# A change to a kernel

A Trainium2 kernel in raw Bass. Each change is traced through the code before it is run; then its result is given, and at the end why.

## The inputs

From the reference program:

~~~python
D_MODEL = 1024
BATCH = 1
SEQ = 256
DEPTH = 2
CHUNK = 64
Q_BLOCK = 128
N_MIXERS = 2
DIFF_HEADS = 8
DIFF_HEAD_DIM = D_MODEL // (2 * DIFF_HEADS)
SB_HEADS = 16
SB_HEAD_DIM = D_MODEL // SB_HEADS
N_GROUPS = 4
EXPERTS_PER_GROUP = 8
N_EXPERTS = N_GROUPS * EXPERTS_PER_GROUP
TOP_K = 2
EXPERT_HIDDEN = D_MODEL // 2
MOE_BLOCK = 128
RMS_EPS = 1e-6
SUBLN_EPS = 1e-5
CTX_LEN = 256
GRID_W = 64
F_GROUPS = 4
F_GROUP_DIM = D_MODEL // 16
F_WIDTH = F_GROUPS * F_GROUP_DIM
G_HEADS = 4
G_HEAD_DIM = D_MODEL // 16
G_WIDTH = G_HEADS * G_HEAD_DIM
CHUNK_2 = 128
A_HEADS = 8
A_NOPE = D_MODEL // 16
A_ROPE = D_MODEL // 32
A_V = D_MODEL // 16
A_QK = A_NOPE + A_ROPE
A_WIDTH = A_HEADS * A_V
Q_LORA = D_MODEL // 4
KV_LORA = D_MODEL // 8
MIX_WIDTH = F_WIDTH + G_WIDTH + A_WIDTH
IN_WIDTH = 2 * F_WIDTH + 3 * G_WIDTH + Q_LORA + KV_LORA + A_ROPE + A_WIDTH
ROPE_BASE = 10000.0
EPS = 1e-6
_drawn_inputs = setup_inputs
def setup_inputs(seed=0):
    out = dict(first_inputs(seed))
    for name, value in second_inputs(seed + 1).items():
        if name != "x":
            out[name + "_2"] = value
    return out
def setup_inputs(seed=0):
    import zlib
    import numpy as np
    out = dict(_drawn_inputs(seed))
    spreads = {}
    factors = {'norm1_g': 4.693,
     'norm2_g': 3.53,
     'diff_lambda_k1': 8.0,
     'diff_lambda_q2': 8.0,
     'diff_subln_g': 5.337,
     'router_group_b': 7.454,
     'router_expert_b': 5.4,
     'final_norm_g': 2.733,
     'ctx_2': 6.105,
     'b_mod_2': 6.091,
     'norm_g_2': 7.726,
     'g_ln_g_2': 8.0,
     'g_bs_2': 8.0,
     'q_a_g_2': 8.0,
     'w_uq_2': 2.834,
     'kv_a_g_2': 8.0,
     'q_norm_g_2': 8.0,
     'k_norm_g_2': 8.0}
    for name, (base, spread) in spreads.items():
        noise = np.random.default_rng([zlib.crc32(name.encode()), seed]).standard_normal(out[name].shape)
        drawn = base * np.exp(spread * noise) if base else spread * noise
        out[name] = __import__('jax').numpy.asarray(drawn.astype(out[name].dtype))
    for name, factor in factors.items():
        out[name] = (out[name] * factor).astype(out[name].dtype)
    return out
~~~

## The kernel

This version passes the check below. Parts that the changes do not touch are left out, as marked.

~~~python
from contextlib import ExitStack
import concourse.bass as bass
import numpy as np
from concourse import mybir
F32 = mybir.dt.float32
I32 = mybir.dt.int32
ALU = mybir.AluOpType
ACT = mybir.ActivationFunctionType
AX = mybir.AxisListType
P = 128
D = 1024
S = 256
TT = S // P
KT = D // P
HEADS_D = 8
HEADS_S = 16
HD = 64
NG, NE = 4, 8
NX = NG * NE
FH = 512
FK = FH // P
RING = 6
SLOT = KT * 512
NBIG = -1e30
A_HEADS, A_QK, A_NOPE, A_ROPE, A_V = 8, 96, 64, 32, 64
IN_W = 2208
WORK = 19140
SLOTS = 64
QUAD = 4
NQ = NX // QUAD
LIST = 48
# ... lines 32 to 38 stand in the diff
COUNT.update({n: (1, 1, 0, 1) for n in ("v_ss", "v_rms", "v_n", "wsT", "fa_mm", "fa", "ft_mm", "ft", "fm_mm", "f_out", "sg_mm",
                                        "g_out")})
COUNT.update({n: (1, 1, 1, 1) for n in ("c_ss", "c_rms", "c_mm", "cT")})
COUNT.update({n: (2, 2, 2, 2) for n in ("rms2", "h2", "c_n")})
COUNT.update({n: (4, 4, 4, 4) for n in ("h2T_mm", "h2T")})
COUNT.update({n: (10, 10, 2, 10) for n in ("in_mm", "proj")})
COUNT.update({n: (4, 4, 0, 4) for n in ("out_mm", "out_used")})
COUNT.update({n: (2, 2, 0, 2) for n in ("mixT_mm", "mixT")})
CONST_COLS = (("ident", P), ("suffix", P), ("minus", P), ("ones", P), ("before", P), ("iota", P), ("iota_over", P), ("iota_end", SLOTS),
              ("dist0", P), ("dist1", S), ("strict", 3 * P), ("prio4", NG), ("prio8", NE), ("ebase", NX))
CONST_W = sum(w for _, w in CONST_COLS)
CONST2_COLS = (("rope_cos", TT * A_ROPE), ("rope_sin", TT * A_ROPE), ("dft_cos", TT * S), ("dft_sin", TT * S),
               ("grp_cos", P), ("grp_sin", P))
CONST2_W = sum(w for _, w in CONST2_COLS)
def constants():
    i, j = np.arange(P)[:, None], np.arange(P)[None, :]
    k = np.arange(S)[None, :]
    def dist(q, k):
        return np.where(k // 64 <= q // 64, -np.abs(q - k), NBIG)
    strict = np.concatenate([j > i, np.ones((P, P)), j > i], 1)
    row = np.ones((P, 1))
    parts = dict(ident=i == j, suffix=-(i >= j).astype(float), minus=-np.ones((P, P)), ones=np.ones((P, P)), before=i < j,
                 iota=row * j - 2 * S, iota_over=row * (j + P) - 2 * S, iota_end=row * np.arange(S, S + SLOTS) - 2 * S, dist0=dist(i, j), dist1=dist(i + P, k), strict=strict,
                 prio4=row * (NG - np.arange(NG)), prio8=row * (NE - np.arange(NE)), ebase=row * LIST * np.arange(NX))
    first = np.concatenate([np.asarray(parts[n], np.float32) for n, _ in CONST_COLS], 1)
    pos = np.arange(S)
    half = A_ROPE // 2
    inv = (np.float32(10000.0) ** (-np.arange(0, half, 2, dtype=np.float32) / np.float32(half))).astype(np.float32)
    ar, ac = (pos // 64).astype(np.float32)[:, None] * inv, (pos % 64).astype(np.float32)[:, None] * inv
    ang = np.concatenate([ar, ar, ac, ac], 1)
    sign = np.repeat([-1.0, 1.0, -1.0, 1.0], A_ROPE // 4)
    tok = lambda a: np.asarray(a).reshape(TT, P, -1).transpose(1, 0, 2).reshape(P, -1)
    th = 2 * np.pi * ((pos[:, None] * pos[None, :]) % S) / S
    f = np.arange(HD)
    tf = 2 * np.pi * ((f[:, None] * f[None, :]) % HD) / HD
    scale = 1.0 / np.sqrt(S * HD)
    two = np.eye(2)
    second = np.concatenate([tok(np.cos(ang)), tok(np.sin(ang) * sign), tok(np.cos(th)), tok(np.sin(th)),
                             np.kron(two, np.cos(tf)) * scale, -np.kron(two, np.sin(tf)) * scale], 1)
    return {"consts": first.astype(np.float32), "consts2": second.astype(np.float32)}
class Chain:
    def __init__(self, eng, sem):
        self.eng, self.sem, self.n = eng, sem, 0
    def __call__(self, ins):
        self.n += 1
        ins.then_inc(self.sem, 1)
        self.eng.wait_ge(self.sem, self.n)
def build(nc, a, out):
    ctx = ExitStack()
    sb = lambda name, shape, dt=F32: ctx.enter_context(nc.sbuf_tensor(name, shape, dt))
    sems = {}
    def sem(name):
        if name not in sems:
            sems[name] = ctx.enter_context(nc.semaphore(name))
        return sems[name]
    with ctx:
        program(nc, a, out, sb, sem, ctx)
def program(nc, a, out, sb, sem, ctx):
    ring = sb("ring", [P, RING, SLOT])
    cst = sb("cst", [P, CONST_W])
    x = sb("x", [P, TT, D])
    rows = sb("rows", [P, 5, D])
    work = sb("work", [P, WORK])
    small = sb("small", [P, 512])
    most = sb("most", [1, 1], I32)
    picks = sb("picks", [P, 2 * TT], I32)
    psum = ctx.enter_context(nc.psum_tensor("psum", [P, 8, 512], F32))
    bank = [psum[:, i, :] for i in range(8)]
    mod = nc.dram_tensor("mod_scratch", (24, D), F32, kind="Internal").ap()
    modf = mod.rearrange("r (o n) -> o (r n)", o=1)
    expert_rows = nc.dram_tensor("expert_rows", ((NX - QUAD) * LIST, D), F32, kind="Internal").ap()
# ... lines 110 to 113 left out
    ident = C["ident"]
# ... lines 115 to 131 left out
    r_w = work[:, WORK - 324:WORK - 36].rearrange("p (t n) -> p t n", t=KT)
# ... lines 133 to 156 left out
    hT = carve(KT, S)
# ... lines 158 to 161 left out
    oT = hT
    o = h
    sc_ = carve(2, 2, S)
    hf_ = hT.rearrange("p a b -> p (a b)")
# ... lines 166 to 179 left out
    HS_W = QUAD * LIST + SLOTS - LIST
    hS = carve(4 * D)[:, 0:2 * KT * HS_W].rearrange("p (b t n) -> p b t n", b=2, t=KT)
    sel = carve(2, TT, QUAD, LIST)
    carve(2 * TT * QUAD * (SLOTS - LIST))
    s_act = carve(S)
    hid = carve(S)
# ... lines 186 to 192 left out
    TAIL = NX - QUAD
    ACC = (1, 3, 4, 7)
    selw = work[:, 4416:5440].rearrange("p (e t k n) -> p e t k n", e=QUAD, t=TT, k=2)
    selT = work[:, hS_at:hS_at + 1024].rearrange("p (e t q) -> p e t q", e=QUAD, t=TT)
# ... lines 197 to 217 left out
    g4, g4b, g4c, og, eg = (cut(TT, NG) for _ in range(5))
    e32, e32b, memb, place, spot, fits, share, share2 = (cut(TT, NX) for _ in range(8))
# ... lines 220 to 365 left out
        eng.wait_ge(*((sem("pool_weights"), 128 + 160) if p >= 2 else (sem("small_in"), 176)))
# ... lines 367 to 438 left out
    def keep_warm(b, n):
        for _ in range(n):
            nc.tensor.matmul(bank[b][:, 0:S], ident, cst[:, 0:S], start=True, stop=True, skip_group_check=True)
    def turn_stream(pe, p, ts, banks, spare=0, idle=(0, 0)):
        for i in range(TT):
            keep_warm(spare, idle[i])
            pe.wait_ge(sem("h2"), nth("h2", p, i + 1))
            for t in ts:
                ins = nc.tensor.transpose(bank[banks[(t - ts[0]) // 2]][:, (t % 2 * TT + i) * P:(t % 2 * TT + i + 1) * P],
                                          h2[p % 2][:, i, t * P:(t + 1) * P], ident)
# ... lines 449 to 483 left out
        V = nc.vector
# ... lines 485 to 506 left out
        V = nc.vector
# ... lines 508 to 526 left out
        V = nc.vector
# ... lines 528 to 542 left out
        V = nc.vector
# ... lines 544 to 668 left out
        V = nc.vector
# ... lines 670 to 811 left out
    def pe_second(pe, mm):
        T = nc.tensor
        def turn_c(p):
# ... lines 815 to 823 left out
            if p != 2:
                for hd in range(4):
                    T.transpose(bank[4][:, hd * P:(hd + 1) * P], w_gs[:, hd, :], ident)
                T.transpose(bank[3][:, S:S + 4], bsr, ident[0:4, 0:4])
            for i in range(TT):
                if p != 2:
                    for c in range(2):
                        T.transpose(bank[2][:, c * S + i * P:c * S + (i + 1) * P], proj[s][:, i, 1280 + c * P:1408 + c * P], ident)
                ins = T.transpose(bank[3][:, i * P:(i + 1) * P], proj[s][:, i, 1536:1664], ident)
# ... lines 833 to 846 left out
        def unit_turn(p, n):
# ... lines 848 to 852 left out
            for hd in range(A_HEADS):
                ins = T.transpose(bank[4 + hd // 4][0:A_QK, (hd % 4) * P:(hd % 4 + 1) * P], tok[n % 2][:, hd, :], ident)
# ... lines 855 to 883 left out
        def turn_mix(p, c):
            name = ("f_out", "g_out")[c]
            pe.wait_ge(sem(name), every(name, p))
            for k in range(2):
                for i in range(TT):
                    lo = 512 * c + P * k
                    ins = T.transpose(bank[3 - c][:, k * S + i * P:k * S + (i + 1) * P], proj[p % 2][:, i, lo:lo + P], ident)
# ... lines 891 to 904 left out
        def attention(p, k):
# ... lines 906 to 917 left out
            if 2 <= k < len(A) + 2:
# ... lines 919 to 922 left out
                for j in range(n):
                    ins = T.transpose(bank[(7, 2)[u % 2]][:, j * P:(j + 1) * P], pe_[:, u % 3, j * P:(j + 1) * P], ident)
# ... lines 925 to 943 left out
        def out_half(p, n):
# ... lines 945 to 950 left out
            for t in range(0, 4) if first else range(4, 8):
                lhs = mixT[p % 2][:, t, i * P:(i + 1) * P] if t < 4 else a_part(p % 2, t - 4, i)
                ins = mm(bank[(OUT_AT[p] + f) % 2], lhs, wt[:, t, :], t == 0, t == KT - 1)
# ... lines 954 to 997 left out
    def _(sp):
# ... lines 999 to 1044 left out
        for l in range(2):
            for n in range(8):
                weight(l, n)
            for e in range(NX):
                if e == TAIL:
                    sp.wait_ge(sem("cnt"), EACH["cnt"] * l + 1)
                    fullest = sp.value_load(most[0:1, 0:1], min_val=0, max_val=S)
                    with sp.If(fullest > LIST):
# ... lines 1053 to 1056 left out
    def _(pool):
# ... lines 1058 to 1063 left out
            for k, n, which, c in runs(g):
                src = a["ada_w"][which] if which < 2 else a["w_mod_2"][which - 2]
                pool.dma_start(ada_in[:, i % 3, 512 * k:512 * (k + n)],
                               src[:, c * 512:(c + n) * 512].rearrange("(p t) n -> p t n", t=KT)[:, t, :]).then_inc(sem(f"ada_in{i % 3}"), 16)
        def ada_bias(g):
            for c in conds_of(g):
                for k, n, which, c0 in runs(g):
                    src = a["ada_b"][which:which + 1] if which < 2 else a["b_mod_2"][which - 2:which - 1]
                    pool.dma_start(line_rows(k, n, c - conds_of(g)[0]),
                                   src[:, c0 * 512:(c0 + n) * 512].rearrange("a (k n) -> (a k) n", k=n)).then_inc(sem("ada_bias"), 16)
        def ada_store(g):
            pool.wait_ge(sem("ada_row"), g)
            for c in conds_of(g):
                for k, n, which, c0 in runs(g):
                    at_ = which * 6 * D if which < 2 else 12 * D + ((c - 1) * 2 + which - 2) * 3 * D
                    dst = modf[:, at_ + c0 * 512:at_ + (c0 + n) * 512].rearrange("o (k n) -> (o k) n", k=n)
                    pool.dma_start(dst, line_rows(k, n, c - conds_of(g)[0])).then_inc(sem("ada_out"), 16)
        def stored(g):
            pool.wait_ge(sem("ada_out"), line_count(g))
        def norm_load(n):
            l, half = n // 2, n % 2
            r = 6 * l + 3 * half
            pool.wait_ge(sem("h_done"), TT * n)
            row_load(0, mod[r + 1:r + 2, :].to_broadcast((P, D)), "norm_in")
            row_load(1, mod[r:r + 1, :].to_broadcast((P, D)), "norm_in")
            row_load(3, a["norm2_g" if half else "norm1_g"][l:l + 1, :].to_broadcast((P, D)), "norm_in")
        def gate2_load(l):
            if l:
                pool.wait_ge(sem("out_ev"), NX * l)
            r = 6 * l + 5
            for k in range(2):
                pool.dma_start(gate2[k * SLOTS:(k + 1) * SLOTS, :], mod[r:r + 1, k * FH:(k + 1) * FH].to_broadcast(
                    (SLOTS, FH))).then_inc(sem("gate2_in"), 16)
        def router_load(l):
            pool.dma_start(r_w[:, :, 0:NG], a["router_group_w"][l].rearrange("(p t) n -> p t n", t=KT)).then_inc(sem("pool_weights"), 16)
            pool.dma_start(r_w[:, :, NG:], a["router_expert_w"][l].rearrange("(p t) n -> p t n", t=KT)).then_inc(sem("pool_weights"), 16)
            pool.dma_start(r_b[:, 0:NG], a["router_group_b"][l:l + 1, :].to_broadcast((P, NG))).then_inc(sem("pool_weights"), 16)
            pool.dma_start(r_b[:, NG:NG + NX], a["router_expert_b"][l:l + 1].rearrange("a g e -> a (g e)")
                           .to_broadcast((P, NX))).then_inc(sem("pool_weights"), 16)
        pool.wait_ge(sem("line_zero"), 1)
        pool.dma_start(line_rows(0, 4, 0), a["ada_b"][0:1, 0:2048].rearrange("a (k n) -> (a k) n", k=4)).then_inc(sem("first_bias"), 16)
        row_load(3, a["norm1_g"][0:1, :].to_broadcast((P, D)), "norm_in")
        for k, name in enumerate(("diff_lambda_q1", "diff_lambda_k1", "diff_lambda_q2", "diff_lambda_k2")):
            pool.dma_start(lqk[:, k, :], a[name][0:1, :].to_broadcast((P, HD))).then_inc(sem("lam_in"), 16)
        pool.dma_start(sub_g, a["diff_subln_g"][0:1, :].to_broadcast((P, P))).then_inc(sem("lam_in"), 16)
        pool.wait_ge(sem("first_mm"), 4)
        ada_bias(1)
        for l in range(2):
            for i in range(8 * LAST0) if l == 0 else range(8 * LAST0 + 3, 8 * LAST1):
                ada_load(i)
                g = i // 8
                if g > LAST0 * l and i % 8 == 2:
                    ada_store(g)
                if g > LAST0 * l and i % 8 == 4:
                    stored(g)
                    ada_bias(g + 1)
                    if g in (1, 5):
                        row_load(2, mod[6 * l + 2:6 * l + 3, :].to_broadcast((P, D)), "gate1_in")
                    if g in (2, 6):
                        norm_load(2 * l + 1)
                        gate2_load(l)
# ... lines 1125 to 1131 stand in the diff
                stored(LAST0)
                norm_load(2)
                ada_bias(LAST0 + 1)
            else:
                pool.wait_ge(sem("h_done"), TT * 4)
                pool.dma_start(y_raw, a["ctx_2"][0].rearrange("(t p) d -> p t d", p=P)).then_inc(sem("y_in"), 16)
                norm_rows(pool, 0)
                row_load(3, a["final_norm_g"].rearrange("(a n) -> a n", a=1).to_broadcast((P, D)), "norm_in")
                ada_store(LAST1)
            pool.wait_ge(sem("picks"), l + 1)
            for par in range(2):
                pool.wait_ge(sem(f"out_st{par}"), 32 * TAIL // 2 * (l + 1))
            pool.wait_ge(sem("selT"), EACH["selT"] * (l + 1))
            for t in range(TT):
                for k in range(2):
                    pool.indirect_dma_start(
                        y_rows[k][:, t, :], None, expert_rows,
                        bass.IndirectOffsetOnAxis(ap=picks[:, 2 * t + k:2 * t + k + 1], axis=0)).then_inc(sem(f"y_rows{t}"), 16)
            if l == 0:
                for i in range(8 * LAST0, 8 * LAST0 + 3):
                    ada_load(i)
            else:
                pool.wait_ge(sem("v_ss"), 1)
                norm_rows(pool, 1)
        stored(LAST1)
        pool_second(pool)
    def stick_act(act, link, copy):
        act.preload_act_table_set("natural_log_exp_and_others")
        for k in range(HEADS_S + 2):
            if k < HEADS_S:
                act.wait_ge(sem("s_z"), k + 1)
                t, e_ = sb_t[:, k % 2, :], sb_e[:, k % 2, :]
                if k >= 2:
                    act.wait_ge(sem("s_sp"), k - 1)
                link(nc.scalar.activation(t, bank[k % 3][:, 0:384], ACT.Abs))
                link(nc.scalar.activation(t, t, ACT.Exp, scale=-1.0))
                nc.scalar.activation(e_, t, ACT.Ln, bias=1.0).then_inc(sem("s_ln"), 1)
            if 1 <= k <= HEADS_S:
                j = k - 1
                act.wait_ge(sem("s_log"), j + 1)
                nc.scalar.activation(sb_a[:, j % 2, :], sb_a[:, j % 2, :], ACT.Exp).then_inc(sem("s_a"), 1)
            if k >= 2 and k % 2 == 1:
                c = (k - 3) // 2
                act.wait_ge(sem("s_pv"), 2 * c + 2)
                copy(oT[:, c, :], bank[3 + c % 2][:, 0:S]).then_inc(sem("oT"), 1)
    @block.scalar
    def _(act):
        link = Chain(act, sem("act_step"))
        copy = lambda o_, i_: nc.scalar.activation(o_, i_, ACT.Copy)
        def square_norm(n):
            for t in range(TT):
                if n:
                    act.wait_ge(sem("x_done" if t else "x_half"), n)
                else:
                    act.wait_ge(sem("x_in"), 16)
                link(nc.scalar.activation(h[:, t, :], x[:, t, :], ACT.Square, accum_out=ss[:, t:t + 1]))
                act.wait_ge(sem("eps"), 1)
                nc.scalar.activation(ss[:, t:t + 1], ss[:, t:t + 1], ACT.Sqrt, scale=1.0 / D, bias=small[:, 40:41]).then_inc(sem("rms"), 1)
        def take_hT(n):
            for j in range(4):
                act.wait_ge(sem("hT_mm"), 4 * n + j + 1)
                copy(hT[:, 2 * j:2 * j + 2, :], bank[TURN[n % 2][j]].rearrange("p (t s) -> p t s", t=2)).then_inc(sem("hT_done"), 1)
        def take_qkv(l):
            for i in range(12):
                act.wait_ge(sem("qkv_mm"), EACH["qkv_mm"] * l + i + 1)
# ... lines 1197 to 1219 left out
        def take_gathered(l, c, b):
            act.wait_ge(sem("gat_mm"), EACH["gat_mm"] * l + c + 1)
            i = c % QUAD
            copy(hS[:, c // QUAD % 2, 2 * i:2 * i + 2, 0:QUAD * LIST],
                 bank[b].rearrange("p (t n) -> p t n", t=2)[:, :, 0:QUAD * LIST]).then_inc(sem("hS"), 1)
        def store(l, e):
            act.wait_ge(sem("out_ev"), EACH["out_ev"] * l + e + 1)
            for k in range(2):
                act.dma_start(expert_rows[e * LIST:(e + 1) * LIST, k * FH:(k + 1) * FH],
                              outb[k * SLOTS:k * SLOTS + LIST, e % 2, :]).then_inc(sem(f"out_st{e % 2}"), 16)
# ... lines 1230 to 1239 left out
        def experts(l):
            act.preload_act_table(ACT.Silu)
            for c in range(QUAD):
                take_gathered(l, c, 3 + c)
            for e in range(NX):
                n0 = expert_item(l, e, 0)
                if e == TAIL:
                    store(l, e - 1)
                    act.wait_ge(sem("cnt"), EACH["cnt"] * l + 1)
                    fullest = act.value_load(most[0:1, 0:1], min_val=0, max_val=S)
                    with act.If(fullest > LIST):
                        overflow(l)
                    for j in range(2):
                        act.wait_ge(sem("selT_mm"), EACH["selT"] * l + j + 1)
                        copy(selT[:, 2 * j:2 * j + 2].rearrange("p e t q -> p (e t q)"), bank[(4, 7)[j]]).then_inc(sem("selT"), 1)
# ... lines 1255 to 1261 left out
                act.wait_ge(sem("gu"), EACH["gu"] * l + e + 1)
# ... lines 1263 to 1265 left out
                act.wait_ge(sem("hid_tr"), EACH["hid_tr"] * l + e + 1)
                copy(hidT.rearrange("p j n -> p (j n)"), bank[2][:, 0:S]).then_inc(sem("hidT"), 1)
                if e < NX - QUAD:
                    take_gathered(l, QUAD + e, 3)
# ... lines 1270 to 1274 left out
        for l in range(2):
# ... lines 1276 to 1297 left out
            act.wait_ge(sem("gdiff"), EACH["gdiff"] * l + 1)
            nc.scalar.activation(eg, g4c, ACT.Exp).then_inc(sem("r_exp"), 1)
            act.wait_ge(sem("ediff"), EACH["ediff"] * l + 1)
            nc.scalar.activation(ex, den, ACT.Exp).then_inc(sem("r_exp"), 1)
# ... lines 1302 to 1307 left out
    def _(dve):
        link = Chain(dve, sem("dve_step"))
        V = nc.vector
# ... lines 1311 to 1313 left out
            V.tensor_tensor(line, bank[7], line, ALU.add).then_inc(sem("ada_row"), 1)
        def first_norm():
            dve.wait_ge(free(3), 1)
            dve.wait_ge(sem("first_bias"), 16)
            V.tensor_tensor(line, bank[7], line, ALU.add).then_inc(sem("first_line"), 1)
            dve.wait_ge(sem("norm_in"), 16)
            dve.wait_ge(sem("first_mm"), 2)
            link(V.scalar_tensor_tensor(rows[:, 0, :], psum[:, 4:6, :].rearrange("p b n -> p (b n)"), 1.0, rows[:, 3, :],
                                        ALU.add, ALU.mult))
            dve.wait_ge(sem("first_mm"), 4)
            for t in range(TT):
                norm_tile(0, t, psum[:, 6:8, :].rearrange("p b n -> p (b n)"))
        def norm_tile(n, t, shift):
            by_chunk = lambda r: r.rearrange("p (c k) -> p k c", k=KT)
            h_ = h[:, t, :].rearrange("p (k c) -> p k c", k=KT)
            dve.wait_ge(sem("rms"), TT * n + t + 1)
            link(V.reciprocal(rstd[:, t:t + 1], ss[:, t:t + 1]))
            link(V.scalar_tensor_tensor(h_, by_chunk(x[:, t, :]), rstd[:, t:t + 1], by_chunk(rows[:, 0, :]), ALU.mult, ALU.mult))
            V.tensor_tensor(h_, h_, by_chunk(shift), ALU.add).then_inc(sem("h_done"), 1)
            if t == TT - 1:
                dve.wait_ge(sem("h_done"), TT * n + TT)
        def gain_row(n):
            dve.wait_ge(sem("norm_in"), 16 * (1 + 3 * n))
            link(V.scalar_tensor_tensor(rows[:, 0, :], rows[:, 0, :], 1.0, rows[:, 3, :], ALU.add, ALU.mult))
        def update_x(n, name, scr):
            gate = rows[:, 2, :]
            gain_row(n + 1)
            dve.wait_ge(sem("gate1_in"), 16 * (n // 2 + 1))
            for i in range(4):
                t, hf = i // 2, i % 2
                dve.wait_ge(sem(name), EACH[name] * (n // 2) + i + 1)
                link(V.tensor_tensor(scr[:, t, hf * 512:hf * 512 + 512], bank[i][:], gate[:, hf * 512:hf * 512 + 512], ALU.mult))
                if hf:
                    V.tensor_tensor(x[:, t, :], x[:, t, :], scr[:, t, :], ALU.add).then_inc(sem("x_done" if t else "x_half"), 1)
                    dve.wait_ge(sem("x_done" if t else "x_half"), n + 1)
                    norm_tile(n + 1, t, rows[:, 1, :])
        def diff_scores(u):
            hd, qt = u // 2, u % 2
            nk = S if qt else P
            dve.wait_ge(sem("a_s"), u + 1)
            s3 = psum[:, 2 * (u % 2):2 * (u % 2) + 2, 0:nk]
            dist = C["dist1" if qt else "dist0"].unsqueeze(1).to_broadcast((P, 2, nk))
            link(V.scalar_tensor_tensor(sc_[u % 3][:, :, 0:nk], dist, 2.0 ** (-(hd + 1)), s3, ALU.mult, ALU.add))
            V.tensor_reduce(small[:, 48 + 2 * (u % 3):50 + 2 * (u % 3)], sc_[u % 3][:, :, 0:nk], AX.X, ALU.max,
                            negate=True).then_inc(sem("a_max"), 1)
            dve.wait_ge(sem("a_max"), u + 1)
        def diff_combine(u):
            nk = S if u % 2 else P
            dve.wait_ge(sem("a_exp"), 2 * u + 2)
            if u >= 3:
                dve.wait_ge(sem("a_tr"), u - 2)
            r = small[:, 344 + 2 * (u % 3):346 + 2 * (u % 3)]
            sums = small[:, 56 + 2 * (u % 3):58 + 2 * (u % 3)]
            link(V.reciprocal(r, sums))
            link(V.tensor_scalar(r[:, 1:2], r[:, 1:2], lam, None, ALU.mult))
            link(V.tensor_scalar(aw[u % 3][:, 0:nk], sc_[u % 3][:, 1, 0:nk], r[:, 1:2], None, ALU.mult))
            V.scalar_tensor_tensor(aw[u % 3][:, 0:nk], sc_[u % 3][:, 0, 0:nk], r[:, 0:1], aw[u % 3][:, 0:nk],
                                   ALU.mult, ALU.add).then_inc(sem("a_n"), 1)
            dve.wait_ge(sem("a_n"), u + 1)
        def diff_out(u):
            dve.wait_ge(sem("a_pv"), u + 1)
            V.tensor_copy(o[:, u % 2, (u // 2) * P:(u // 2 + 1) * P], bank[4 + u % 2][:, 0:P]).then_inc(sem("a_o"), 1)
        def router(l):
# ... lines 1377 to 1383 stand in the diff
            link(V.tensor_tensor(e32, le, r_b[:, NG:].unsqueeze(1).to_broadcast((P, TT, NX)), ALU.add))
            def first_max(hot, t_, mx, tmp, prio, n_):
                link(V.tensor_reduce(mx, t_, AX.X, ALU.max))
                link(V.tensor_tensor(tmp, t_, bc(mx, n_), ALU.is_ge))
                link(V.tensor_tensor(tmp, tmp, prio.unsqueeze(1).to_broadcast((P, TT, n_)), ALU.mult))
                link(V.tensor_reduce(pm, tmp, AX.X, ALU.max))
                link(V.tensor_tensor(hot, tmp, bc(pm, n_), ALU.is_equal))
            first_max(og, g4, gm, g4b, C["prio4"], NG)
            V.tensor_tensor(g4c, g4, bc(gm, NG), ALU.subtract).then_inc(sem("gdiff"), 1)
            e4 = e32.rearrange("p t (g e) -> p t g e", g=NG)
            e4b = e32b.rearrange("p t (g e) -> p t g e", g=NG)
            for t in range(TT):
                link(V.tensor_tensor(e4b[:, t], e4[:, t], og[:, t].unsqueeze(2).to_broadcast((P, NG, NE)), ALU.mult))
            link(V.tensor_reduce(e8, e32b.rearrange("p t (g e) -> p t e g", g=NG), AX.X, ALU.add))
            first_max(o1, e8, m1, t8, C["prio8"], NE)
            link(V.scalar_tensor_tensor(e8b, o1, -3e38, e8, ALU.mult, ALU.add))
            first_max(o2, e8b, m2, t8, C["prio8"], NE)
            V.tensor_tensor(den, m2, m1, ALU.subtract).then_inc(sem("ediff"), 1)
            for k, o_ in enumerate((o1, o2)):
                link(V.tensor_tensor(hot[:, k].rearrange("p t (g e) -> p t g e", g=NG),
                                     o_.unsqueeze(2).to_broadcast((P, TT, NG, NE)),
                                     og.unsqueeze(3).to_broadcast((P, TT, NG, NE)), ALU.mult))
            V.tensor_tensor(memb, hot[:, 0], hot[:, 1], ALU.add).then_inc(sem("memb"), 1)
            dve.wait_ge(sem("r_exp"), EACH["r_exp"] * l + 2)
            link(V.tensor_reduce(gs, eg, AX.X, ALU.add))
            link(V.tensor_scalar(den, ex, 1.0, None, ALU.add))
            link(V.tensor_tensor(den, den, gs, ALU.mult))
            link(V.reciprocal(w1, den))
            link(V.tensor_tensor(w2, w1, ex, ALU.mult))
            dve.wait_ge(sem("rank_mm"), EACH["rank_mm"] * l + 1)
            rank = bank[2][:, 0:TT * NX].rearrange("p (t e) -> p t e", t=TT)
            link(V.scalar_tensor_tensor(place, memb, -2.0 * S, rank, ALU.mult, ALU.add))
            for q in range(2):
                pick(l, q)
            link(V.tensor_reduce(small[0:1, 304:305], bank[2][0:1, TT * NX:TT * NX + NX], AX.X, ALU.max))
            V.tensor_copy(most[0:1, 0:1], small[0:1, 304:305]).then_inc(sem("cnt"), 1)
            link(V.scalar_tensor_tensor(spot, rank, LIST - 1.0, C["ebase"].unsqueeze(1).to_broadcast((P, TT, NX)), ALU.min, ALU.add))
            link(V.tensor_scalar(fits, rank, LIST - 0.5, None, ALU.is_lt))
            link(V.memset(spot[:, :, TAIL:], 0.0))
            link(V.memset(fits[:, :, TAIL:], 0.0))
            for k, part in enumerate((share, share2)):
                link(V.tensor_tensor(part, hot[:, k], w12[:, k, :].unsqueeze(2).to_broadcast((P, TT, NX)), ALU.mult))
            link(V.tensor_tensor(share, share, share2, ALU.add))
            for k in range(2):
                link(V.tensor_tensor(share2, hot[:, k], fits, ALU.mult))
                link(V.tensor_reduce(kept[:, k, :], share2, AX.X, ALU.add))
                link(V.tensor_tensor(share2, hot[:, k], spot, ALU.mult))
                link(V.tensor_reduce(row_of[:, k, :], share2, AX.X, ALU.add))
            link(V.tensor_tensor(w12, w12, kept, ALU.mult))
            V.tensor_copy(picks.rearrange("p (t k) -> p k t", t=TT), row_of).then_inc(sem("picks"), 1)
        def pick(l, q):
            V.tensor_tensor(sel[:, q % 2], C["iota"][:, 0:LIST].unsqueeze(1).unsqueeze(1).to_broadcast((P, TT, QUAD, LIST)),
                            place[:, :, QUAD * q:QUAD * q + QUAD].unsqueeze(3).to_broadcast((P, TT, QUAD, LIST)),
                            ALU.is_equal).then_inc(sem("sel"), 1)
        def choose_tail(l, i):
            e = TAIL + i
            if i == 0:
                link(V.memset(selw, 0.0))
            w_ = selw[:, i, :, :, 0:LIST]
            link(V.tensor_tensor(w_, C["iota"][:, 0:LIST].unsqueeze(1).unsqueeze(1).to_broadcast((P, TT, 2, LIST)),
                                 place[:, :, e:e + 1].unsqueeze(3).to_broadcast((P, TT, 2, LIST)), ALU.is_equal))
            V.tensor_tensor(w_, w_, share[:, :, e:e + 1].unsqueeze(3).to_broadcast((P, TT, 2, LIST)), ALU.mult).then_inc(
                sem("selw"), 1)
# ... lines 1447 to 1450 left out
        def combine(l):
# ... lines 1452 to 1454 left out
            for t in range(TT):
                dve.wait_ge(sem("acc"), EACH["acc"] * l + t + 1)
# ... lines 1457 to 1462 left out
        def overflow(l):
            at = cst[:, 5 * P:7 * P + SLOTS]
            o_pe, o_act_done, o_dve = (sem(f"over_{n_}{l}") for n_ in ("pe", "act", "dve"))
            for step in range(NX * NOVER):
                e, j = step // NOVER, step % NOVER
                V.tensor_tensor(o_sel, at[:, LIST + j * SLOTS:LIST + (j + 1) * SLOTS].unsqueeze(1).unsqueeze(1).to_broadcast(
# ... lines 1469 to 1481 left out
        def experts(l):
            dve.wait_ge(sem("gate2_in"), 32 * (l + 1))
            for e in range(NX):
                down = expert_item(l, e, 2)
                dve.wait_ge(sem("silu"), EACH["silu"] * l + e + 1)
                V.tensor_tensor(hid, s_act, gu_bank(e)[:, S:2 * S], ALU.mult).then_inc(sem("hid"), 1)
                q = e // QUAD
                if e % QUAD == 1 and q + 2 < NQ:
                    dve.wait_ge(sem("gat_mm"), EACH["gat_mm"] * l + QUAD * (q + 1))
# ... lines 1491 to 1499 left out
                if TAIL - QUAD <= e < TAIL:
                    choose_tail(l, e - TAIL + QUAD)
# ... lines 1502 to 1504 left out
                if e >= TAIL + 2:
                    dve.wait_ge(sem("scat"), EACH["scat"] * l + e - TAIL - 1)
# ... lines 1507 to 1509 left out
                if e == TAIL - 1:
                    dve.wait_ge(sem("cnt"), EACH["cnt"] * l + 1)
                    fullest = dve.value_load(most[0:1, 0:1], min_val=0, max_val=S)
                    with dve.If(fullest > LIST):
# ... lines 1514 to 1588 left out
    def _(pe):
        T = nc.tensor
        def mm(out_, lhsT, rhs, start, stop):
            return T.matmul(out_, lhsT, rhs, start=start, stop=stop, skip_group_check=True)
# ... lines 1593 to 1601 left out
        def transpose_h(n):
# ... lines 1603 to 1605 left out
            for tile in range(TT):
# ... lines 1607 to 1609 left out
                for t in range(KT):
                    ins = T.transpose(bank[TURN[n % 2][t // 2]][:, (t % 2 * TT + tile) * P:(t % 2 * TT + tile + 1) * P],
                                      h[:, tile, t * P:(t + 1) * P], ident)
                    if tile and t % 2:
                        ins.then_inc(sem("hT_mm"), 1)
        def qkv(l):
            b = L_BASE[l]
            pe.wait_ge(sem("hT_done"), 8 * l + 4)
            for i in range(12):
# ... lines 1619 to 1621 left out
                if i >= 4:
                    pe.wait_ge(sem("qkv"), EACH["qkv"] * l + i - 3)
                w = wslot(n, KT, 512)
                if i < 8:
                    for c in range(2):
                        for t in range(KT):
                            col = (i % 2) * 256 + c * P
                            ins = mm(bank[i % 4][:, c * S:(c + 1) * S], w[:, t, col:col + P], hT[:, t, :], t == 0, t == KT - 1)
# ... lines 1630 to 1635 left out
                else:
                    tile = (i - 8) // 2
                    for t in range(KT):
                        ins = mm(bank[i % 4][:], hT[:, t, tile * P:(tile + 1) * P], w[:, t, :], t == 0, t == KT - 1)
# ... lines 1640 to 1647 left out
        def projection(l):
# ... lines 1649 to 1657 left out
            for hf in range(2):
                pe.wait_ge(sem("proj_mm"), EACH["proj_mm"] * l + 4)
# ... lines 1660 to 1664 left out
        def diff_attention():
            pe.wait_ge(sem("qkv"), 12)
            for k in range(16 + 4):
# ... lines 1668 to 1675 left out
                                 kT[lo:lo + HD, hd, 0:nk], True, True)
                    ins.then_inc(sem("a_s"), 1)
                if 3 <= k < 19:
                    u = k - 3
                    pe.wait_ge(sem("a_n"), u + 1)
                    if u:
                        pe.wait_ge(sem("a_pT"), u)
                    for j in range(1 + u % 2):
                        ins = T.transpose(bank[6][:, j * P:(j + 1) * P], aw[u % 3][:, j * P:(j + 1) * P], ident)
                    ins.then_inc(sem("a_tr"), 1)
                if k >= 4:
                    u = k - 4
                    hd = u // 2
                    pe.wait_ge(sem("a_pT"), u + 1)
                    if u >= 2:
                        pe.wait_ge(sem("a_o"), u - 1)
                    n = 1 + u % 2
                    for j in range(n):
                        ins = mm(bank[4 + u % 2][:, 0:P], awT[u % 3][:, j, :], v[:, j, hd * P:(hd + 1) * P],
                                 j == 0, j == n - 1)
                    ins.then_inc(sem("a_pv"), 1)
                for i in DIFF_ITEMS[k]:
                    ada_item(i)
            pe.wait_ge(sem("sub_done"), 1)
            for j in range(4):
                for i in range(4):
                    t, tile = 2 * j + i // 2, i % 2
                    ins = T.transpose(bank[j][:, i * P:(i + 1) * P], o[:, tile, t * P:(t + 1) * P], ident)
                ins.then_inc(sem("oT_mm"), 1)
            pe.wait_ge(sem("oT"), 4)
        def stick_attention():
            pe.wait_ge(sem("qkv"), 24)
            for k in range(HEADS_S + 2):
                if k < HEADS_S:
                    c, lo = k // 2, HD * (k % 2)
                    if k >= 3:
                        pe.wait_ge(sem("s_log"), k - 2)
                    b = bank[k % 3]
                    mm(b[:, 0:S], kT[lo:lo + HD, c, 0:P], qT[lo:lo + HD, c, :], True, True)
                    mm(b[:, S:384], kT[lo:lo + HD, c, P:S], qT[lo:lo + HD, c, P:S], False, True).then_inc(sem("s_z"), 1)
                if 1 <= k <= HEADS_S:
                    j = k - 1
                    b, s = bank[j % 3], sb_sp[:, j % 2, :]
                    pe.wait_ge(sem("s_sp"), j + 1)
                    mm(b[:, 0:S], C["suffix"], s[:, 0:S], False, True)
                    mm(b[:, P:S], C["minus"], s[:, S:384], False, True)
                    mm(b[:, S:384], C["suffix"], s[:, S:384], False, True).then_inc(sem("s_c"), 1)
                if k >= 2:
                    j = k - 2
                    c, lo = j // 2, HD * (j % 2)
                    b = bank[3 + c % 2]
                    pe.wait_ge(sem("s_a"), j + 1)
                    if c >= 2:
                        pe.wait_ge(sem("oT"), 4 + c - 1)
                    hd = slice(j * HD, (j + 1) * HD)
                    mm(b[lo:lo + HD, 0:S], v[:, 0, hd], sb_a[:, j % 2, 0:S], True, False)
                    mm(b[lo:lo + HD, P:S], v[:, 1, hd], sb_a[:, j % 2, S:384], False, True).then_inc(sem("s_pv"), 1)
                if 1 <= k < 9:
                    ada_item(47 + k)
                if 11 <= k < 17:
                    ada_item(45 + k)
            pe.wait_ge(sem("oT"), 12)
# ... lines 1738 to 1747 stand in the diff
            keep_warm(1, (9, 12)[l])
            pe.wait_ge(sem("memb"), EACH["memb"] * l + 1)
            r = bank[2]
            mm(r[:, 0:NX], C["before"], memb[:, 0], True, True)
            mm(r[:, NX:2 * NX], C["ones"], memb[:, 0], True, False)
            mm(r[:, NX:2 * NX], C["before"], memb[:, 1], False, True)
            mm(r[:, 2 * NX:3 * NX], C["ones"], memb[:, 0], True, False)
            mm(r[:, 2 * NX:3 * NX], C["ones"], memb[:, 1], False, True).then_inc(sem("rank_mm"), 1)
            pe.wait_ge(sem("sel"), EACH["sel"] * l + 1)
            for c in range(QUAD):
                for i in range(2):
                    ins = gather(sel[:, 0], 2 * c + i, bank[3 + c][:, i * S:i * S + QUAD * LIST])
                ins.then_inc(sem("gat_mm"), 1)
        def gather(pick, t, dst):
            for tile in range(TT):
                ins = mm(dst, h[:, tile, t * P:(t + 1) * P], pick[:, tile], tile == 0, tile == 1)
            return ins
        def gate_up(n0, who, b):
            for t in range(KT):
                for half in range(2):
                    ins = mm(b[half * SLOTS:(half + 1) * SLOTS, :], who[:, t, :], pair_half(n0, t, half), t == 0, t == KT - 1)
            return ins
        def turn(src):
            for j in range(2):
                ins = T.transpose(bank[2][:, j * P:(j + 1) * P], src[:, j * P:(j + 1) * P], ident)
            return ins
        def down(n, src, b):
            w = wdown(n)
            for t in range(FK):
                for k in range(2):
                    ins = mm(bank[b][k * SLOTS:(k + 1) * SLOTS, :], src[:, t % 2, t // 2 * SLOTS:(t // 2 + 1) * SLOTS],
                             w[:, t, k * 512:(k + 1) * 512], t == 0, t == FK - 1)
            return ins
        def overflow(l):
            o_pe, o_act_done, o_dve = (sem(f"over_{n_}{l}") for n_ in ("pe", "act", "dve"))
            pe.wait_ge(sem("out_ev"), EACH["out_ev"] * l + TAIL)
            for step in range(NX * NOVER):
                if step % NOVER == 0:
                    pe.wait_ge(sem(f"over_in{l}"), 48 * (step // NOVER + 1))
                pe.wait_ge(o_dve, 4 * step + 1)
                for tile in range(TT):
                    T.transpose(bank[2][:, tile * P:(tile + 1) * P], o_sel[:, tile].rearrange("p k n -> p (k n)"), ident)
                for t in range(KT):
                    ins = gather(o_sel[:, :, 0], t, bank[4][:, t * SLOTS:(t + 1) * SLOTS])
                ins.then_inc(o_pe, 1)
                pe.wait_ge(o_act_done, 4 * step + 2)
                gate_up(0, o_h, bank[0]).then_inc(o_pe, 1)
                pe.wait_ge(o_dve, 4 * step + 2)
                turn(o_hid).then_inc(o_pe, 1)
                pe.wait_ge(o_act_done, 4 * step + 4)
                down(2, o_hidT, 5).then_inc(o_pe, 1)
                pe.wait_ge(o_dve, 4 * step + 3)
                for i, b in enumerate(OVER_BANKS):
                    t, k = i // 2, i % 2
                    half = slice(k * SLOTS, (k + 1) * SLOTS)
                    ins = mm(bank[b], o_selT[half, t, :], o_out[half, :], True, True)
                ins.then_inc(o_pe, 1)
                pe.wait_ge(o_dve, 4 * step + 4)
        def turn_tail():
            for i in range(QUAD):
                for t in range(TT):
                    ins = T.transpose(bank[(4, 7)[i // 2]][:, (i % 2 * TT + t) * P:(i % 2 * TT + t + 1) * P],
                                      selw[:, i, t].rearrange("p k n -> p (k n)"), ident)
                if i % 2:
                    ins.then_inc(sem("selT_mm"), 1)
        def scatter(l, e):
            if e == TAIL:
                pe.wait_ge(sem("selT"), EACH["selT"] * (l + 1))
            pe.wait_ge(sem("out_ev"), EACH["out_ev"] * l + e + 1)
            for t in range(TT):
                for k in range(2):
                    half = slice(k * SLOTS, (k + 1) * SLOTS)
                    ins = mm(bank[ACC[2 * t + k]], selT[half, e - TAIL, t, :], outb[half, e % 2, :], e == TAIL, e == NX - 1)
                if e == NX - 1:
                    ins.then_inc(sem("acc"), 1)
                elif t:
                    ins.then_inc(sem("scat"), 1)
        def experts(l):
            for e in range(NX):
                n0, q, i = expert_item(l, e, 0), e // QUAD, e % QUAD
# ... lines 1828 to 1837 left out
                if e == TAIL:
                    pe.wait_ge(sem("cnt"), EACH["cnt"] * l + 1)
                    fullest = pe.value_load(most[0:1, 0:1], min_val=0, max_val=S)
                    with pe.If(fullest > LIST):
                        overflow(l)
                    pe.wait_ge(sem("selw"), EACH["selw"] * (l + 1))
# ... lines 1844 to 1846 left out
                if i == 0:
                    pe.wait_ge(sem("hS"), EACH["hS"] * l + QUAD * (q + 1))
                loaded(pe, n0)
                loaded(pe, n0 + 1)
                gate_up(n0, hS[:, q % 2, :, i * LIST:i * LIST + SLOTS], gu_bank(e)).then_inc(sem("gu"), 1)
                if e > TAIL:
                    scatter(l, e - 1)
                if q + 1 < NQ:
                    pe.wait_ge(sem("sel"), EACH["sel"] * l + q + 2)
                    pe.wait_ge(sem("hS"), EACH["hS"] * l + QUAD * (q + 1) + i)
                    gather(sel[:, (q + 1) % 2], 2 * i, bank[3][:, 0:QUAD * LIST])
                pe.wait_ge(sem("hid"), EACH["hid"] * l + e + 1)
                turn(hid).then_inc(sem("hid_tr"), 1)
                if q + 1 < NQ:
                    gather(sel[:, (q + 1) % 2], 2 * i + 1, bank[3][:, S:S + QUAD * LIST]).then_inc(sem("gat_mm"), 1)
                loaded(pe, n0 + 2)
                pe.wait_ge(sem("hidT"), EACH["hidT"] * l + e + 1)
                if e >= 2:
                    pe.wait_ge(sem("out_ev"), EACH["out_ev"] * l + e - 1)
# ... lines 1866 to 1915 left out
~~~

## The check

Each version is built for the chip and then run in the instruction-level simulator with its race detector on. The run must end, and the outputs must be finite and agree with the reference within bounds. A version can fail by a data race, a semaphore race, a deadlock, NaN or inf, wrong values, a read of memory that it has not written, or a refusal by the build. The simulator fills memory that was never written with NaN and refuses most reads of bytes that still belong to an earlier tile.

## Change 1, to the kernel above

~~~diff
--- before.py
+++ after.py
@@ -32,7 +32,7 @@
 NOVER = -(-(S - LIST) // SLOTS)
 EACH = dict(qkv_mm=12, qkv=12, proj_mm=4, oT=4, cnt=1, gat_mm=NX, hS=NX, gu=NX, silu=NX, hid=NX, hid_tr=NX, hidT=NX,
             out_ev=NX,
-            selw=QUAD, selT=2, scat=QUAD - 1, acc=TT, sel=NQ, logits=1, memb=1, rank_mm=1, gdiff=1, ediff=1, r_exp=2, picks=1)
+            selw=QUAD, selT=2, scat=QUAD - 1, acc=TT, sel=NQ, logits=2, memb=1, rank_mm=1, gdiff=1, ediff=1, r_exp=2, picks=1)
 COUNT = {n: (4, 4, 2, 4) for n in ("u_mm", "tok", "u_ss", "u_rms", "u_n", "u_tr", "uT")}
 COUNT.update({n: (16, 16, 0, 16) for n in ("a_s", "a_max", "a_exp", "a_n", "a_tr", "a_pT")})
 COUNT.update({n: (8, 8, 0, 8) for n in ("a_pv", "a_o")})
@@ -1125,7 +1125,7 @@
                 if i == 2:
                     router_load(0)
                 if i == 8 * LAST0 + 6:
-                    pool.wait_ge(sem("logits"), 1)
+                    pool.wait_ge(sem("logits"), 2)
                     router_load(1)
             if l == 0:
                 ada_store(LAST0)
@@ -1377,7 +1377,9 @@
             bc = lambda t, n_: t.unsqueeze(2).to_broadcast((P, TT, n_))
             dve.wait_ge(sem("pool_weights"), 64 * (l + 1))
             dve.wait_ge(sem("logits"), EACH["logits"] * l + 1)
+            V.tensor_copy(hid[0:NG + NX, :], bank[2][0:NG + NX, 0:S]).then_inc(sem("logits_out"), 1)
             link(V.memset(hS[:, :, :, QUAD * LIST:], 0.0))
+            dve.wait_ge(sem("logits"), EACH["logits"] * l + 2)
             logits = bank[0][:, 0:TT * (NG + NX)].rearrange("p (t n) -> p t n", t=TT)
             lg, le = logits[:, :, 0:NG], logits[:, :, NG:]
             link(V.tensor_tensor(g4, lg, r_b[:, 0:NG].unsqueeze(1).to_broadcast((P, TT, NG)), ALU.add))
@@ -1738,10 +1740,13 @@
         def router(l):
             pe.wait_ge(sem("hT_done"), 8 * l + 8)
             pe.wait_ge(sem("pool_weights"), 64 * (l + 1))
+            for t in range(KT):
+                ins = mm(bank[2][0:NG + NX, 0:S], r_w[:, t, :], hT[:, t, :], t == 0, t == KT - 1)
+            ins.then_inc(sem("logits"), 1)
+            pe.wait_ge(sem("logits_out"), l + 1)
             for tile in range(TT):
-                for t in range(KT):
-                    lhs = hT[:, t, tile * P:(tile + 1) * P]
-                    ins = mm(bank[0][:, tile * (NG + NX):(tile + 1) * (NG + NX)], lhs, r_w[:, t, :], t == 0, t == KT - 1)
+                ins = T.transpose(bank[0][:, tile * (NG + NX):(tile + 1) * (NG + NX)], hid[0:NG + NX, tile * P:(tile + 1) * P],
+                                  ident[0:NG + NX, 0:NG + NX])
             ins.then_inc(sem("logits"), 1)
             if l == 0:
                 ada_item(31)
~~~

### Trace

1. The diff, hunk by hunk.
   - `EACH["logits"]` goes from 1 to 2.
   - Pool: the wait before `router_load(1)` goes from `logits` 1 to 2.
   - DVE router: a copy of `bank[2][0:36, 0:256]` into `hid[0:36, :]` increments the new `logits_out`. The hS memset stays, then a second `logits` wait at `EACH*l + 2` is added.
   - PE router: eight matmuls into `bank[2][0:36, 0:256]`, a `logits` increment, a wait on `logits_out`, two transposes of `hid` into bank 0, and a second `logits` increment.

2. Semaphore counts. PE increments `logits` twice a layer: values 1, 2 for l=0 and 3, 4 for l=1. DVE waits for 2·0+1=1 and 2 in layer 0, and 3 and 4 in layer 1. `logits_out` is incremented once a layer and PE waits for `l + 1`, so 1 then 2. Can an early increment meet a later wait? PE raises 2 only after `pe.wait_ge(sem("logits_out"), l + 1)`, which DVE raises only after seeing 1. Both semaphores have one incrementing engine in the printed lines, so each wait is met by exactly one history.

3. Could the two waits form a cycle? PE waits for `hT_done`, `pool_weights`, then `logits_out`. DVE waits for `pool_weights`, then the first `logits`, copies, runs the memset and its `dve_step` wait, then takes the second `logits`. The copy precedes the second wait in DVE's program, and PE's first increment precedes PE's wait. The handshake closes. The copy does not go through `link`, so `Chain.n` still matches the `dve_step` increments.

4. Pool's wait. `router_load(1)` sits at `i == 8 * LAST0 + 6`, which falls in the l=1 loop starting at 8·LAST0+3. A value of 2 means layer 0's router matmuls have all read `r_w`, since PE matmuls finish in order. `r_b` is read by DVE after the second `logits`; does the load race it? Before that loop Pool has passed `pool.wait_ge(sem("picks"), l + 1)` with l=0, and `picks` comes at the end of DVE's router, past both `r_b` reads. The order holds. Layer 1's increments need `pool_weights` 128, which that same load supplies, so nothing is starved.

5. New matmuls. `lhsT = r_w[:, t, :]` is [128, 36] and `rhs = hT[:, t, :]` is [128, 256], giving [36, 256] fp32, or 1024 bytes of a 2048-byte bank. Output starts at partition 0. With `start` at t=0 and none for t=1 to 7, it is one ordinary accumulation group. The values are the old logits transposed: the same t pairs `r_w` with `hT`, and `hid[n, token]` is logit n of that token.

6. Who owned bank 2 before? `update_x` reads banks 0 to 3 on DVE and only then raises `h_done` for the last tile. The transposes of h follow in the TURN banks, whose definition is left out, and ACT drains them with `take_hT`. PE's `hT_done` wait of `8 * l + 8` covers all eight copies, so a TURN containing bank 2 would also be drained. Afterwards `rank_mm` writes bank 2; does that overwrite an unread result? PE passed `logits_out`, raised by the completed copy, so the read is over. No two engines are on the bank together.

7. Copy legality. The source is PSUM partitions 0:36, fp32, the destination SBUF partitions 0:36, both [36, 256]. The Trainium skill's PSUM page lets VectorE read PSUM and has TensorE reading only SBUF, so staging through `hid` respects both engines' ports.

8. The transposes. Input `hid[0:36, tile*128:...]` is [36, 128], identity [36, 36] from the corner of `ident`, output `bank[0][:, 0:36]` and `[:, 36:72]`, each 128 partitions. All bytes of `hid[0:36, 0:256]` were written by the copy. Does tile 1 damage tile 0? The skill's PSUM page says a starting matmul clears bits over the bank but not data, so columns 0:36 stay. DVE's view of bank 0 is 2×36=72 columns, tile-major, matching the writes exactly.

9. Memory under `hid`. Its carve follows `hS` (4096 columns), `sel` (2·2·4·48=768), a 256-column piece and `s_act` (256), so the hS memset and `hid` are disjoint. Could `hid` overlay `hT`, which was live until now? The first `logits` increment is on the final matmul and all hT reads in the router are at or before it; the transposes no longer read hT. Both the copy and the memset follow that wait. Other overlays from attention were consumed before h was normalised, and `h` itself is used by `gather` beside `hid` in the experts, so they must be apart. The carve reset lies in left-out lines, so exact offsets are not formed.

10. Later reuse of `hid`. In `experts`, DVE writes `hid` with `V.tensor_tensor(hid, s_act, ...)`. PE's transposes have finished by the second `logits`, which DVE has waited for. In layer 1 the copy comes after layer 0's `turn(hid)`, whose result reached `hidT` and `out_ev` long before the next attention. The write-after-read order closes.

11. Neighbours on PE. After the second increment come `ada_item(31)` for l=0 and `keep_warm(1, ...)`, which writes bank 1. DVE reads bank 0 for g4 and e32 while PE writes bank 1, so no bank is shared. `ada_item`'s body is left out, but DVE picks its results from bank 7, and its position after the logits is unchanged.

12. Numerics. Each logit is still a sum over the same 1024 products in eight fp32 steps, and the identity transpose only moves the value. Top-2 choices should not shift.

13. Weighing. No printed line gives a fault. The riskiest new access is the early write of `hid` beside live `hT` and PE's read of it; the first `logits` increment on the t=7 matmul, `logits_out`, and DVE's wait at `EACH["logits"] * l + 2` close it. What remains open is an unseen waiter on `logits` or an overlay in the carve. The forecast is that it passes.

Verdict before the run: it passes the check (chance of passing: 85 in 100).

### Result

The version passed the check. It also gave the right result on a Trainium2 chip.

## Why change 1 passed

A near version failed with a data race:

~~~text
RaceCondition: Single-core race (core 0)
WRITE(work) without proper synchronization with prior op WRITE(work) which is DVE instruction #151, but this WRITE is only synchronized with DVE instructions through #150.
Prior Instruction I-5012 : DVE Memset wait:S[pool_weights]>=64 out=[dt.float32@work_set+8384:[[19140, 128], [208, 16], [1, 16]]] mode=Const constant=0  update:S[dve_step]++1
Current Instruction I-1270 : ACT Activation wait:S[hT_mm]>=5 out=[dt.float32@work_set+8192:[[19140, 128], [1, 512]]] in=[dt.float32@psum_set+2048:[[4096, 128], [1, 512]], 0, 1, 0] func=ActivationFunctionType.Copy  update:S[hT_done]++1
~~~

From that version to this one:

~~~diff
--- before.py
+++ after.py
@@ -1377,7 +1377,7 @@
             bc = lambda t, n_: t.unsqueeze(2).to_broadcast((P, TT, n_))
             dve.wait_ge(sem("pool_weights"), 64 * (l + 1))
-            link(V.memset(hS[:, :, :, QUAD * LIST:], 0.0))
             dve.wait_ge(sem("logits"), EACH["logits"] * l + 1)
             V.tensor_copy(hid[0:NG + NX, :], bank[2][0:NG + NX, 0:S]).then_inc(sem("logits_out"), 1)
+            link(V.memset(hS[:, :, :, QUAD * LIST:], 0.0))
             dve.wait_ge(sem("logits"), EACH["logits"] * l + 2)
             logits = bank[0][:, 0:TT * (NG + NX)].rearrange("p (t n) -> p t n", t=TT)
~~~

The place that could most easily have broken is `V.memset(hS[:, :, :, QUAD * LIST:], 0.0)`, because `hS` lies on `hT`. The message fixes this. The memset starts at 8384 and `QUAD * LIST` is 192, so `hS` starts at 8192, where ACT's `copy(hT[:, 2 * j:2 * j + 2, :], ...)` writes 512 columns. Memset rows 0 and 1 (8384 to 8399, 8592 to 8607) fall inside that write.

In the near version the memset follows only the wait `pool_weights>=64`, which says nothing about `hT`. The checker therefore found I-5012 and I-1270 unordered. `hT_mm>=5` is `4 * n + j + 1` with n=1, j=0, so this is layer 0.

In this version the memset stands after `dve.wait_ge(sem("logits"), EACH["logits"] * l + 1)`. That increment sits on the t=7 matmul, which PE issues after `pe.wait_ge(sem("hT_done"), 8 * l + 8)`. All ACT writes and the router's reads of `hT` are then over; the Trainium skill's TensorE page has matmuls completing in program order. In the old kernel the single `logits` wait gave the same protection. The deciding rule, that a write to shared bytes needs a semaphore path from another engine's earlier accesses, comes from the message. The near version on a chip: not run.

The trace in hindsight. Step 9 decided it: "Both the copy and the memset follow that wait". That order keeps `hT` safe, though the step asked only whether `hid` might overlay it. Step 13 names the wrong riskiest access, "the early write of `hid` beside live `hT`". `hT` is 8 × 256 = 2048 columns from 8192, while `hid` is carved after the 4096 columns of `hS`, which start at 8192. The buffer on `hT` is `hS`.

The semaphore counts 1, 2, 3, 4 and the 72 logit columns recount correctly. Steps 6, 9 and 11 rested partly on left-out lines: the TURN banks, the carve reset and `ada_item`. The pass settles the open doubts about an unseen `logits` waiter and the carve in the simulator; the chip run gave right results.

To carry over. When a change splits a wait that guarded a write into overlaid memory, check which buffer shares those bytes and that the write still follows an increment raised after the old buffer's last read.
